# A change to a kernel

A Trainium2 kernel in raw Bass. Each change is traced through the code before it is run; then its result is given, and at the end why.

## The inputs

From the reference program:

~~~python
D_MODEL = 1024
BATCH = 1
SEQ = 256
DEPTH = 2
N_MEM = 256
CONV_WIDTH = D_MODEL
CONV_KERNEL = 31
DIFF_HEADS = 8
DIFF_HEAD_DIM = D_MODEL // DIFF_HEADS // 2
ATTN_WIDTH = DIFF_HEADS * 2 * DIFF_HEAD_DIM
IN_COLS = 2 * CONV_WIDTH + 3 * ATTN_WIDTH + 2 * D_MODEL
Q_BLOCK = 128
ROPE_THETA = 10000.0
X_HEADS = 4
X_HEAD_DIM = D_MODEL // X_HEADS
N_GROUPS = 4
EXPERTS_PER_GROUP = 8
N_EXPERTS = N_GROUPS * EXPERTS_PER_GROUP
TOP_K = 2
EXPERT_FF = D_MODEL // 2
MOE_BLOCK = 128
RMS_EPS = 1e-6
LN_EPS = 1e-5
kernel_name = 'hybrid_conformer_diffattn_hmoe_encoder'
_drawn_inputs = setup_inputs
def setup_inputs(seed: int = 0) -> dict:
    key = jax.random.key(seed)
    ks = iter(jax.random.split(key, 40))
    def w(shape, fan_in):
        return jax.random.normal(next(ks), shape, jnp.float32) * (fan_in ** -0.5)
    def gain(shape):
        return 1.0 + 0.02 * jax.random.normal(next(ks), shape, jnp.float32)
    def small(shape, s):
        return s * jax.random.normal(next(ks), shape, jnp.float32)
    L, D = DEPTH, D_MODEL
    return {
        'x': jax.random.normal(next(ks), (BATCH, SEQ, D), jnp.float32),
        'mem': jax.random.normal(next(ks), (BATCH, N_MEM, D), jnp.float32),
        'positions': jnp.broadcast_to(jnp.arange(SEQ, dtype=jnp.int32), (BATCH, SEQ)),
        'norm_mix_g': gain((L, D)),
        'w_in': w((L, D, IN_COLS), D),
        'conv_dw': w((L, CONV_KERNEL, CONV_WIDTH), CONV_KERNEL),
        'conv_db': small((L, CONV_WIDTH), 0.02),
        'conv_ln_g': gain((L, CONV_WIDTH)),
        'conv_ln_b': small((L, CONV_WIDTH), 0.02),
        'w_conv_out': w((L, CONV_WIDTH, D), CONV_WIDTH),
        'lam_q1': small((L, DIFF_HEAD_DIM), 0.1),
        'lam_k1': small((L, DIFF_HEAD_DIM), 0.1),
        'lam_q2': small((L, DIFF_HEAD_DIM), 0.1),
        'lam_k2': small((L, DIFF_HEAD_DIM), 0.1),
        'subln_g': gain((L, 2 * DIFF_HEAD_DIM)),
        'w_attn_out': w((L, ATTN_WIDTH, D), ATTN_WIDTH),
        'w_out': w((L, D, D), D),
        'norm_mem_g': gain((L, D)),
        'norm_x_g': gain((L, D)),
        'w_xq': w((L, D, D), D),
        'w_xkv': w((L, D, 2 * D), D),
        'w_xo': w((L, D, D), D),
        'norm_ffn_g': gain((L, D)),
        'w_group': w((L, D, N_GROUPS), D),
        'b_group': small((L, N_GROUPS), 0.01),
        'w_router': w((L, D, N_EXPERTS), D),
        'b_router': small((L, N_EXPERTS), 0.01),
        'w1': w((L, N_EXPERTS, D, EXPERT_FF), D),
        'w3': w((L, N_EXPERTS, D, EXPERT_FF), D),
        'w2': w((L, N_EXPERTS, EXPERT_FF, D), EXPERT_FF),
        'final_norm_g': gain((D,)),
    }
def setup_inputs(seed=0):
    import zlib
    import numpy as np
    out = dict(_drawn_inputs(seed))
    spreads = {}
    factors = {'norm_x_g': 5.616, 'b_group': 3.303, 'final_norm_g': 2.925}
    for name, (base, spread) in spreads.items():
        noise = np.random.default_rng([zlib.crc32(name.encode()), seed]).standard_normal(out[name].shape)
        drawn = base * np.exp(spread * noise) if base else spread * noise
        out[name] = __import__('jax').numpy.asarray(drawn.astype(out[name].dtype))
    for name, factor in factors.items():
        out[name] = (out[name] * factor).astype(out[name].dtype)
    return out
~~~

## The kernel

This version passes the check below. Parts that the changes do not touch are left out, as marked.

~~~python
import math
from contextlib import ExitStack
import numpy as np
import concourse.bass as bass
from concourse import mybir
P = 128
F32 = mybir.dt.float32
F32R = mybir.dt.float32r
I32 = mybir.dt.int32
ALU = mybir.AluOpType
ACT = mybir.ActivationFunctionType
AX = mybir.AxisListType
LAYERS = 2
T = 256
TT = T // P
D = 1024
DC = D // P
# ... lines 18 to 22 left out
GROUPS = 4
PER_GROUP = 8
EXPERTS = GROUPS * PER_GROUP
FF = D // 2
FC = FF // P
SLAB = 512
RING = 6
PAIRS = EXPERTS // 2
# ... lines 31 to 36 stand in the diff
K_WR = DC * ROWS
K_RB = K_WR + DC * NR
K_SUB = K_RB + NR
K_LAM = K_SUB + 1
K_XG = K_LAM + 1
NPK = K_XG + DC
C_ID = 0
C_TRI = C_ID + P
C_MEAN = C_TRI + P
C_IOTA = C_MEAN + P
C_THR = C_IOTA + CAP
C_DESC = C_THR + MAX_PASSES - 1
# ... lines 49 to 56 left out
PROD = 3 * TURNS // 2
C_FWD = C_OML + LAYERS
C_INV = C_FWD + 3 * 2 * PROD
C_TAPS = C_INV + 2 * P
NCON = C_TAPS + 2 * PROD
# ... lines 62 to 65 left out
SIN_MAX = 3.1415925
# ... lines 67 to 69 left out
EXTRA_SLOT = 9
FIRST_PAIRS = [(6, 7, 4, 8, 3, 2), (0, 1, 5, EXTRA_SLOT, 6, 7)]
PAIR_SLOTS = [(5, 6, 7, 4, 8, 2), (3, 0, 1, 5, 6, 7), (4, 8, 2, 3, 0, 1)]
KINDS = len(PAIR_SLOTS)
TRIPLES = PAIRS // KINDS
UP_HALF = 4
UPS = 2 * UP_HALF
PER_PAIR = UPS + 4
LAND = 2
QUARTERS = 4
SPLITS = 4
NQ = QUARTERS * len(SLABS)
BANKS = 8
# ... lines 83 to 98 left out
def banks_of_jobs():
    where, used, at = {}, [0] * BANKS, [-1] * BANKS
# ... lines 101 to 105 left out
        elif job in pairs("ct"):
            banks = (0, 2, 3, 4)
        elif job in ("v.2", "v.3") or job.startswith("gate"):
# ... lines 109 to 114 left out
        at[b] = n
# ... lines 116 to 118 left out
WHERE, USED = banks_of_jobs()
EARLY_IN = [sum(WHERE[j][0] == b for j in EARLY_JOBS) for b in range(BANKS)]
UNFREED = ("router0", "router1", "rank", "counts")
def last_quarters():
    at = {}
# ... lines 124 to 133 left out
def bank(job):
    return WHERE[job][0]
def turn(job):
    return WHERE[job][1]
class Chain:
    def __init__(self, eng, sem):
        self.eng, self.sem, self.n = eng, sem, 0
    def note(self, ins):
        ins.then_inc(self.sem, 1)
        self.n += 1
        return self.n
    def after(self, n):
        self.eng.wait_ge(self.sem, n)
    def link(self, ins):
        self.after(self.note(ins))
def constants():
# ... lines 150 to 164 left out
    for t in range(P):
        cos, sin = np.cos(angle * t) * 2 / PERIOD, np.sin(angle * t) * 2 / PERIOD
        back = np.concatenate([cos + sin, sin, -cos])
        c[0:PROD, C_INV + t] = back[0:PROD]
        c[0:PROD, C_INV + P + t] = back[PROD:]
        c[PROD, C_INV + t] = 1.0
# ... lines 171 to 177 stand in the diff
    c[:, C_INVF] = np.exp(step * (p % HALF).astype(np.float32) / np.float32(HALF))
    c[:, C_MLO] = (p // CAP) % 2 == 0
    c[:, C_MHI] = (p // CAP) % 2 == 1
# ... lines 181 to 184 left out
def encoder(nc, consts, x, mem, positions, norm_mix_g, w_in, conv_dw, conv_db, conv_ln_g, conv_ln_b, w_conv_out,
            lam_q1, lam_k1, lam_q2, lam_k2, subln_g, w_attn_out, w_out, norm_mem_g, norm_x_g, w_xq, w_xkv, w_xo,
            norm_ffn_g, w_group, b_group, w_router, b_router, w1, w3, w2, final_norm_g, out):
    with ExitStack() as ctx:
        def sb(name, shape, dt=F32):
            return ctx.enter_context(nc.sbuf_tensor(name, shape, dt))
        def sem(name):
            return ctx.enter_context(nc.semaphore(name))
        ring = sb("ring", [P, RING, DC * SLAB])
        ring_at = nc.sbuf_base - RING * DC * SLAB * 4
        h_u = sb("h_u", [P, 2, TT * D])
        h = h_u[:, 0, :].rearrange("p (s d) -> p s d", s=TT)
        uT = h_u[:, 1, :].rearrange("p (c t) -> p c t", c=DC)
        big = sb("big", [P, 7, DC * T])
        big_at = nc.sbuf_base - 7 * DC * T * 4
        memT = sb("memT", [P, DC, T])
        cst = sb("cst", [P, NCON])
        pk = sb("pk", [P, LAYERS, NPK])
# ... lines 203 to 212 stand in the diff
        operand_bytes = DC * T * 4
        wsplit = nc.alloc_sbuf_tensor_at("weight_split", [P, SPLITS, 2, DC * P], F32R,
                                         offset=ring_at + LAND * DC * SLAB * 4).ap()
        xsplit = nc.alloc_sbuf_tensor_at("operand_split", [P, 4, DC, T], F32R,
                                         offset=ring_at + LAND * DC * SLAB * 4 + SPLITS * quarter_bytes).ap()
# ... lines 218 to 243 left out
        xqT = chunks(4)
        gate_a = chunks(5)
        o_all = big[:, 6, :].rearrange("p (s e) -> p s e", s=ATTN_STEPS)
# ... lines 247 to 254 stand in the diff
        rb = cur[:, K_RB:K_SUB]
        sub_col = cur[:, K_SUB:K_SUB + 1]
        neglam = cur[:, K_LAM:K_LAM + 1]
        expert_gain = cur[:, K_XG:NPK]
# ... lines 259 to 269 left out
        E = wk(0, 2, 2, T)
# ... lines 271 to 277 left out
        ss = small[:, 82:84]
# ... lines 279 to 289 left out
        roff = [0]
        def rt(*shape):
            n = int(np.prod(shape))
            a = rbuf[:, roff[0]:roff[0] + n]
            roff[0] += n
            if len(shape) == 1:
                return a
# ... lines 297 to 325 stand in the diff
        spread = rt(TT, 2, 2, CAP)
        xe = rt(DC, 2 * CAP)
        up_t = rt(FC, 2, CAP)
        y_sb = sqo[:].rearrange("p g e -> p (g e)")
        rbuf = tail
        roff[0] = 0
# ... lines 332 to 334 left out
        up_in = [sem(f"up_slabs_landed_kind_{t}") for t in range(KINDS)]
        down_in = [sem(f"down_slabs_landed_kind_{t}") for t in range(KINDS)]
        first_up_in = [sem(f"up_slabs_landed_pair_{n}") for n in range(2)]
        first_down_in, second_down_in = sem("down_slabs_landed_pair_0"), [sem(f"down_halves_{k}_landed_pair_1") for k in range(2)]
        last_up_in = [sem(f"last_up_halves_{k}_landed") for k in range(2)]
        last_down_in = [sem(f"last_down_halves_{k}_landed") for k in range(2)]
        mixer_done = sem("mixer_buffers_free")
        slab_in = [sem(f"dense_slab_landed_{i}") for i in range(LAND)]
        freed = sem("expert_slots_freed")
        ident_in, cst_in, x_in, par_in, pos_in, mem_in, lam_in, sub_in, router_in = (sem(n) for n in (
            "identity_in", "consts_in", "x_in", "params_in", "pos_in", "mem_in", "lambdas_in", "subln_in", "router_params_in"))
        st_rows, st_pk, st_mss, st_mvar, st_msq, st_mn, st_mt, st_mg = (sem("setup_" + n) for n in (
            "rows_turned", "rows_kept", "mem_squares", "mem_variance", "mem_root", "mem_normed", "mem_turned",
            "mem_kept"))
        st_ang, st_cs, st_dot, st_exp, st_ch = (sem("setup_" + n) for n in (
            "angles", "sincos", "lambda_dots", "lambda_exps", "vector_chain"))
# ... lines 351 to 356 stand in the diff
                "up_first_half", "up_done", "up_out", "up_turned", "silu_ready", "hidden_ready", "down_done", "down_out"))
        added = [sem(f"moe_added_{s}") for s in range(TT)]
        fin_g, fin_ss, fin_var, fin_sq, fin_ch, fin_out, out_done = (sem("final_" + n) for n in (
            "gain_in", "squares", "variance", "root", "chain", "rows_ready", "stored"))
        each = {}
        def layered(count, name):
            made = sem(name)
            each[made.num] = count
            return made
        unread = [sum(WHERE[j][0] == b for j in UNFREED) for b in range(BANKS)]
        full = [layered(USED[b], f"bank_full_{b}") for b in range(BANKS)]
        free = [layered(USED[b] - unread[b], f"bank_free_{b}") for b in range(BANKS)]
        dch, ach = sem("vector_chain"), sem("scalar_chain")
# ... lines 370 to 373 left out
        m_hi, xo_hi = (layered(4, n) for n in ("merged_high", "cross_high"))
        conv_hi_ready, conv_lo_ready = (layered(1, n) for n in ("conv_high_ready", "conv_low_ready"))
        n_ss, n_var, n_root, n_inv, n_ready, n_turned, n_ready_act = (layered(c, "norm_" + n) for c, n in (
            (4 * TT, "squares"), (3, "variance"), (3, "root"), (3, "root_inverse"), (2, "first_rows_ready"),
# ... lines 378 to 383 stand in the diff
        v_ready = layered(4, "v_ready")
        s_full, nm_ready, a_ready, at_full, at_ready = (layered(ATTN_STEPS, "attn_" + n) for n in (
            "scores", "max_ready", "mix_ready", "mix_turned", "mix_columns"))
        exp_ready = layered(2 * ATTN_STEPS, "attn_exp_ready")
# ... lines 388 to 393 left out
        h_ready = layered(8, "h_ready")
# ... lines 395 to 397 left out
        r_diff, r_exp, r_gap, r_gexp, r_mask, rank_ready = (layered(1, "router_" + n) for n in (
# ... lines 399 to 402 left out
        def slab_source(name, L):
            kind, half = name[:-1], int(name[-1])
# ... lines 405 to 441 left out
        def _(sp):
# ... lines 443 to 450 left out
            def up(L, i, j, at, landed):
                sp.dma_start(up_slot(at), up_source((w1, w3)[j % 2], L, 2 * i + j // 2)).then_inc(landed, 16)
            def up_half(L, i, j, at, k, landed):
                cs = slice(k * DC // 2, (k + 1) * DC // 2)
                sp.dma_start(up_slot(at)[:, cs, :],
                             up_source((w1, w3)[j % 2], L, 2 * i + j // 2)[:, cs, :]).then_inc(landed, 16)
# ... lines 457 to 461 left out
            def pair(L, i, kind, after_last=False):
                n = sp.snap(m)
                at = PAIR_SLOTS[kind]
                if after_last:
                    sp.wait_ge(freed, n * PER_PAIR + PER_PAIR + UPS)
                else:
                    sp.wait_ge(freed, n * PER_PAIR + UPS)
                up(L, i, 0, at[0], up_in[kind])
                if not after_last:
                    sp.wait_ge(freed, n * PER_PAIR + PER_PAIR)
                up(L, i, 1, at[1], up_in[kind])
                up(L, i, 2, at[2], up_in[kind])
                if not after_last:
                    sp.wait_ge(freed, n * PER_PAIR + PER_PAIR + UPS)
                up(L, i, 3, at[3], up_in[kind])
                if after_last:
                    sp.wait_ge(freed, n * PER_PAIR + 2 * PER_PAIR)
                for e in range(2):
                    down(L, i, e, at[4 + e], down_in[kind])
                sp.reg_add(m, m, 1)
            def third_pair(L, i):
                n = sp.snap(m)
                at = PAIR_SLOTS[i]
                sp.wait_ge(freed, n * PER_PAIR + UPS)
                up(L, i, 0, at[0], up_in[i])
                up(L, i, 1, at[1], up_in[i])
                sp.wait_ge(freed, n * PER_PAIR + PER_PAIR)
                up(L, i, 2, at[2], up_in[i])
                up(L, i, 3, at[3], up_in[i])
                sp.wait_ge(freed, n * PER_PAIR + PER_PAIR + UPS)
# ... lines 492 to 494 left out
            def last_pair(L):
                n, i = sp.snap(m), PAIRS - 1
                at = PAIR_SLOTS[0]
                sp.wait_ge(freed, n * PER_PAIR + PER_PAIR)
                for j in range(3):
                    up_half(L, i, j, at[j], 0, last_up_in[0])
                sp.wait_ge(freed, n * PER_PAIR + PER_PAIR + UP_HALF)
# ... lines 502 to 504 left out
                sp.wait_ge(freed, n * PER_PAIR + PER_PAIR + UPS)
# ... lines 506 to 510 left out
            def first_pairs(L, due):
                zero, one = FIRST_PAIRS
# ... lines 513 to 516 left out
                sp.wait_ge(*due(full[bank("px3")], turn("px3")))
                up(L, 0, 3, zero[3], first_up_in[0])
                sp.wait_ge(*due(w_lo, NQ))
                up(L, 1, 1, one[1], first_up_in[1])
                sp.wait_ge(*due(w_used, NQ - 2))
                down(L, 0, 0, zero[4], first_down_in)
# ... lines 523 to 531 stand in the diff
                    for e in range(2):
                        down_half(L, 1, e, one[4 + e], k, second_down_in[k])
                if L:
                    sp.reg_add(m, m, 2)
            for L in range(LAYERS):
                due = layer_counts(L)
                n_pair = sp.snap(m)
                for n, name in enumerate(SLABS):
                    if n < LAND:
                        if L:
                            sp.wait_ge(freed, n_pair * PER_PAIR + PER_PAIR)
# ... lines 543 to 547 left out
                    if L == 0 and n == 1:
                        sp.dma_start(cst[:, P:NCON], consts[:, P:NCON]).then_inc(cst_in, 16)
# ... lines 550 to 560 left out
                sp.sem_inc(np_seen, 1)
# ... lines 562 to 572 left out
            for s in range(TT):
                for half in range(HALVES):
                    cols = slice(half * SLAB, (half + 1) * SLAB)
                    sp.wait_ge(fin_out, HALVES * s + half + 1)
                    sp.dma_start(out[0, s * P:(s + 1) * P, cols], uN[:, s, cols]).then_inc(out_done, 16)
            sp.wait_ge(out_done, 16 * TT * HALVES)
# ... lines 579 to 626 left out
        def _(act):
# ... lines 628 to 655 left out
            for L in range(LAYERS):
# ... lines 657 to 691 left out
                def turned(kind, dst, row, j):
                        b = bank(f"{kind}{j}")
                        act.wait_ge(*due(full[b], turn(f"{kind}{j}")))
                        for c in range(2):
                            ins = act.activation(dst[:, 2 * j + c, :], ps[:, b, c * T:(c + 1) * T], ACT.Copy,
                                                 scale=par[:, 2 * j + c, row:row + 1])
                            if c == 0:
                                ins.then_inc(n_turned, 1)
                            else:
                                ins.then_inc(free[b], 1)
# ... lines 702 to 762 left out
                def silu_columns():
                    for j in range(4):
                        b = bank(f"ct{j}")
                        act.wait_ge(*due(full[b], turn(f"ct{j}")))
                        for c in range(2):
                            n = 2 * j + c
                            ins = act.activation(conv[:, n, :], ps[:, b, c * T:(c + 1) * T], ACT.Silu,
# ... lines 770 to 795 left out
                for s in range(ATTN_STEPS + 1):
                    if s < ATTN_STEPS:
# ... lines 798 to 801 left out
                        for c in range(2):
                            ins = act.activation(E[:, s % 2, c, :], ps[:, score_banks(s) + c, 0:T], ACT.Exp,
# ... lines 804 to 917 left out
            for s in range(TT):
                act.wait_ge(added[s], act.snap(u))
                act.activation(uT[:, s * FC:(s + 1) * FC, :].rearrange("p c t -> p (c t)"), h_sum(s), ACT.Square,
                               accum_out=ss[:, s:s + 1]).then_inc(fin_ss, 1)
                act.wait_ge(fin_var, s + 1)
                act.activation(ss[:, s:s + 1], ss[:, s:s + 1], ACT.Sqrt).then_inc(fin_sq, 1)
        @block.vector
        def _(dve):
            sc = Chain(dve, st_ch)
            dve.wait_ge(st_mss, TT)
            dve.tensor_scalar(mss, mss, 1.0 / D, RMS_EPS, ALU.mult, ALU.add).then_inc(st_mvar, 1)
# ... lines 929 to 931 left out
            for s in range(TT):
                dve.tensor_scalar(mem_diag[:, s, :], ident, mss[:, s:s + 1], None, ALU.mult).then_inc(st_mn, 1)
# ... lines 934 to 936 left out
            dve.sem_inc(st_pk, 1)
            def keep_mem(j):
                dve.wait_ge(st_mt, j + 1)
                dve.tensor_copy(memT[:, 2 * j:2 * j + 2, :],
                                ps[:, 2 + j, :].rearrange("p (c t) -> p c t", c=2)).then_inc(st_mg, 1)
# ... lines 942 to 947 stand in the diff
                sc.link(dve.tensor_scalar(ang, posf, cst[:, C_INVF:C_INVF + 1], None, ALU.mult))
                kk = wk(1536, 2, T)
                sc.link(dve.tensor_scalar(kk[:, 1, :], ang, 1.0 / (2 * math.pi), 0.0, ALU.mult, ALU.add))
                sc.link(dve.tensor_scalar(kk[:, 0, :], ang, 1.0 / (2 * math.pi), 0.25, ALU.mult, ALU.add))
# ... lines 952 to 958 left out
                ins = dve.tensor_scalar(red, red, SIN_MAX, -SIN_MAX, ALU.min, ALU.max)
                ins.then_inc(st_ang, 1)
            def lambda_dots():
# ... lines 962 to 966 left out
                dve.tensor_reduce(small[:, 104:108], lp, AX.X, ALU.add).then_inc(st_dot, 1)
# ... lines 968 to 981 left out
            for L in range(LAYERS):
                due = layer_counts(L)
                low_done = [0]
                def low_to(q):
                    for k in range(low_done[0], min(q, NQ)):
                        dve.wait_ge(*due(w_hi, k + 1))
                        dve.tensor_tensor(split_quarter(k, 1), landed_quarter(k), split_quarter(k, 0).bitcast(F32),
                                          ALU.subtract).then_inc(w_lo, 1)
# ... lines 990 to 1009 left out
                def turned(kind, dst, row, j):
                        job = f"{kind}{j}"
                        dve.wait_ge(*due(full[bank(job)], turn(job)))
                        dve.tensor_tensor(dst[:, 2 * j:2 * j + 2, :], both(job), bcast(job, 2 * j, row),
                                          ALU.mult).then_inc(free[bank(job)], 1)
                def low(job, dst, c, n, have, scale, ready):
                    hi, lo = (d[:, c:c + n, :] for d in dst)
                    at = c % 2
# ... lines 1018 to 1049 left out
                def gated(j):
                    job, s, half = f"a.{j}", j % 2, j // 2
# ... lines 1052 to 1192 left out
                def add_to_h(kind, base, jobs=range(4)):
                    for j in jobs:
                        job, s, half = f"{kind}{j}", j % 2, j // 2
                        low_ahead(job)
                        dve.wait_ge(*due(full[bank(job)], turn(job)))
                        hs = h[:, s, half * SLAB:(half + 1) * SLAB]
                        dve.tensor_tensor(hs, hs, ps[:, bank(job), :], ALU.add).then_inc(h_ready, 1)
                        dve.wait_ge(*due(h_ready, base + j + 1))
                        dve.sem_inc(free[bank(job)], 1)
                dve.wait_ge(*due(merged_ready, 4))
                dve.sem_inc(mixer_done, 1)
# ... lines 1204 to 1220 left out
                def px_out(hd):
                    job = f"px{hd}"
                    dve.wait_ge(*due(full[bank(job)], turn(job)))
# ... lines 1224 to 1226 left out
                    dve.tensor_tensor(lo, both(job), hi.bitcast(F32), ALU.subtract).then_inc(xo_ready, 1)
                    dve.wait_ge(*due(xo_ready, hd + 1))
                    dve.sem_inc(free[bank(job)], 1)
# ... lines 1230 to 1240 left out
                px_out(2)
                px_out(3)
                add_to_h("xo.", 4, (0, 1))
# ... lines 1244 to 1297 stand in the diff
                    if n is not None:
                        dve.wait_ge(xg_done, n)
                        dve.wait_ge(spread_ready, n * 2)
                    dve.tensor_tensor(sel, two(rank, i).unsqueeze(3).to_broadcast([P, TT, 2, CAP]),
                                      iota.unsqueeze(1).unsqueeze(1).to_broadcast([P, TT, 2, CAP]),
                                      ALU.is_equal).then_inc(sel_ready, 1)
# ... lines 1304 to 1311 left out
                def pair_tokens(n):
                    dve.wait_ge(xg_done, n + 1)
                    dve.tensor_tensor(xe, ps[:, 0, :].rearrange("p (c s) -> p c s", c=DC),
                                      expert_gain.unsqueeze(2).to_broadcast([P, DC, 2 * CAP]),
                                      ALU.mult).then_inc(xe_ready, 1)
# ... lines 1317 to 1325 left out
                def pair_two_on(i):
                    n = dve.snap(u)
                    pair_tail(n)
# ... lines 1329 to 1337 stand in the diff
                ch.link(dve.tensor_scalar(cnt1, cnt1, float(D), None, ALU.mult))
                ch.link(dve.tensor_tensor(thr7, cst[:, C_THR:C_THR + MAX_PASSES - 1],
                                          cnt1.to_broadcast([P, MAX_PASSES - 1]), ALU.is_lt))
                ch.link(dve.tensor_reduce(cnt1, thr7, AX.X, ALU.add))
                dve.tensor_scalar(npass_i[:], cnt1, 1.0, None, ALU.add).then_inc(rank_ready, 1)
                dve.wait_ge(*due(rank_ready, 1))
                dve.sem_inc(np_ready, 1)
# ... lines 1345 to 1351 stand in the diff
                pair_tail(dve.snap(u))
                pair_tail(dve.snap(u), more=False)
                passes = dve.value_load(npass_i[0:1, 0:1], min_val=1, max_val=MAX_PASSES)
# ... lines 1355 to 1361 stand in the diff
                        pair_ahead(dve.snap(u) + 1, 1)
                        with dve.Fori(0, PAIRS - 2) as i:
                            pair_two_on(i)
                        pair_tail(dve.snap(u))
# ... lines 1366 to 1371 left out
            for s in range(TT):
                dve.wait_ge(fin_ss, s + 1)
                dve.tensor_scalar(ss[:, s:s + 1], ss[:, s:s + 1], 1.0 / D, RMS_EPS, ALU.mult, ALU.add).then_inc(fin_var, 1)
# ... lines 1375 to 1381 left out
        def _(pe):
# ... lines 1383 to 1412 left out
            for L in range(LAYERS):
                due = layer_counts(L)
                def begin(job):
                    if turn(job) > 1:
                        pe.wait_ge(*due(free[bank(job)], turn(job) - 1))
                    return ps[:, bank(job), :]
# ... lines 1419 to 1496 left out
                def turn_norm(kind, src, jobs=range(4)):
                    for j in jobs:
                        job = f"{kind}{j}"
                        turn_rows(begin(job), src, j).then_inc(full[bank(job)], 1)
# ... lines 1501 to 1659 left out
                def xvalues(hd):
# ... lines 1661 to 1668 left out
                    last.then_inc(full[bank(f"px{hd}")], 1)
# ... lines 1670 to 1688 left out
                def route(ks):
                    for s in range(TT):
                        dst = begin(f"router{s}")
                        for k in ks:
                            if s == 0 and k % 2 == 0:
                                pe.wait_ge(*due(free[bank(f"nf{k // 2}")], turn(f"nf{k // 2}")))
                                if k % 4 == 2:
                                    pe.wait_ge(*due(n_turned, k // 4 + 1))
                            last = pe.matmul(dst[:, 0:NR], uT[:, k, s * P:(s + 1) * P], wr[:, k, :],
                                             start=(k == 0), stop=(k == DC - 1))
                        if ks[-1] == DC - 1:
                            last.then_inc(full[bank(f"router{s}")], 1)
                def route_first_half(c):
                    if c == 0:
                        pe.wait_ge(*due(h_ready, 6))
                        turn_norm("nf", h, (0, 1))
# ... lines 1705 to 1733 stand in the diff
                        for s in range(TT):
                            last = pe.matmul(ps[:, 0, c * 2 * CAP:(c + 1) * 2 * CAP], uN[:, s, c * P:(c + 1) * P],
# ... lines 1736 to 1741 stand in the diff
                        last = pe.transpose(ps[:, 2, s * P:(s + 1) * P],
                                            spread[:, s].rearrange("p e w s -> p (e w s)"), ident)
                    last.then_inc(gt_done, 1)
                def first_tokens():
                    n = pe.snap(u)
# ... lines 1747 to 1755 stand in the diff
                            e = j // 2
                            last = pe.matmul(ps[CAP * j:CAP * (j + 1), 1, :], xe[:, k, e * CAP:(e + 1) * CAP],
                                             up_slot(slots[j])[:, k, :], start=(k == 0), stop=(k == DC - 1),
# ... lines 1759 to 1765 stand in the diff
                    pe.wait_ge(up_done, n + 1)
                    pe.sem_inc(freed, UPS - UP_HALF)
# ... lines 1768 to 1773 left out
                def down_product(n, slots, landed):
                    pe.wait_ge(upt_ready, n + 1)
                    for f in range(FC):
                        if f % 2 == 0:
                            pe.wait_ge(*landed[f // 2])
                        for j in range(4):
                            e, half = j // 2, j % 2
# ... lines 1781 to 1785 left out
                    pe.sem_inc(freed, PER_PAIR - UPS)
                def scatter(n):
                    pe.wait_ge(y_out, n + 1)
                    for s in range(TT):
                        for half in range(HALVES):
                            last = pe.matmul(ps[:, 4 + 2 * s + half, :], scat[:, half, s * P:(s + 1) * P], y_sb,
# ... lines 1792 to 1800 stand in the diff
                    if more:
                        gather(n + 1, 1)
                    down_product(n, slots, downs)
                    if more:
                        turn_spread(n + 1)
                    scatter(n)
# ... lines 1807 to 1810 left out
                def last_pair():
                    c = pe.snap(ends)
                    pair(PAIR_SLOTS[0], [(last_up_in[k], c * 64 + 64) for k in range(2)],
                         [(last_down_in[k], c * 32 + 32) for k in range(2)], more=False)
# ... lines 1815 to 1823 stand in the diff
                        kind_pair(kind)
                pe.wait_ge(*due(rank_ready, 1))
                passes = pe.value_load(npass_i[0:1, 0:1], min_val=1, max_val=MAX_PASSES)
# ... lines 1827 to 1851 left out
~~~

## The check

Each version is built for the chip and then run in the instruction-level simulator with its race detector on. The run must end, and the outputs must be finite and agree with the reference within bounds. A version can fail by a data race, a semaphore race, a deadlock, NaN or inf, wrong values, a read of memory that it has not written, or a refusal by the build. The simulator fills memory that was never written with NaN and refuses most reads of bytes that still belong to an earlier tile.

## Change 1, to the kernel above

~~~diff
--- before.py
+++ after.py
@@ -31,6 +31,9 @@
 CAP = 32
 MAX_PASSES = T // CAP
 HALVES = D // SLAB
+TOP = 8
+BIG = 3e38
+HUGE = 1e38
 R_LNG, R_LNB, R_MIX, R_MEM, R_X, R_FFN = range(6)
 ROWS = 6
 NR = GROUPS + EXPERTS
@@ -171,7 +174,7 @@
     for k in range(KERN):
         re, im = np.cos(angle * k), -np.sin(angle * k)
         c[k, C_TAPS:C_TAPS + 2 * PROD] = np.concatenate([re, im - re, re + im])
-    c[:, C_IOTA:C_IOTA + CAP] = np.arange(CAP)
+    c[:, C_IOTA:C_IOTA + CAP] = (np.arange(CAP) + 1) / D
     c[:, C_THR:C_THR + MAX_PASSES - 1] = CAP * np.arange(1, MAX_PASSES)
     c[:, C_DESC:C_DESC + EXPERTS] = EXPERTS - np.arange(EXPERTS)
     step = np.float32(-math.log(10000.0))
@@ -203,10 +206,12 @@
         cur = sb("cur", [P, NPK])
         rope_cs = sb("rope_cs", [P, 2, T])
         work = sb("work", [P, 2304])
+        work_at = nc.sbuf_base - 2304 * 4
         small = sb("small", [P, 224])
         mem_diag = work[:, 2048 - TT * P:2048].rearrange("p (s t) -> p s t", s=TT)
         npass_i = sb("npass_i", [P, 1], I32)
         sqo = sb("sqo", [P, ATTN_STEPS // 4, P])
+        rank_sums = sb("rank_sums", [P, 2, P], F32R)
         tail = sb("tail", [P, 2 * T + SLAB + FC * 2 * CAP])
         ps = ctx.enter_context(nc.psum_tensor("ps", [P, 8, SLAB], F32))
         quarter_bytes = 2 * DC * P * 4
@@ -247,8 +252,7 @@
         uN = rows(6)
         memN = rows(3)
         ident = cst[:, C_ID:C_ID + P]
-        tri = cst[:, C_TRI:C_TRI + P]
-        mean_m = cst[:, C_MEAN:C_MEAN + P]
+        tri, mean_m = rank_sums[:, 0], rank_sums[:, 1]
         iota = cst[:, C_IOTA:C_IOTA + CAP]
         par = cur[:, 0:K_WR].rearrange("p (c r) -> p c r", c=DC)
         wr = cur[:, K_WR:K_RB].rearrange("p (c n) -> p c n", c=DC)
@@ -297,29 +301,28 @@
             names = "abcd"[:len(shape)]
             return a.rearrange(f"p ({' '.join(names)}) -> p {' '.join(names)}",
                                **{k: s for k, s in zip(names[:-1], shape[:-1])})
-        logit = rt(TT, NR)
-        m_g = rt(TT)
+        picked_r = nc.alloc_sbuf_tensor_at("picked", [P, TT, EXPERTS], F32R, offset=work_at).ap()
+        picked = picked_r.bitcast(F32)
+        roff[0] += TT * EXPERTS
+        logit = rt(TT, TOP - GROUPS + NR)
+        lg = logit[:, :, TOP - GROUPS:TOP]
+        best_g = rt(TT, TOP)
+        left_g = rt(TT, TOP)
         d_g = rt(TT, GROUPS)
         e_g = rt(TT, GROUPS)
         g_w = rt(TT)
-        eq_g = rt(TT, GROUPS)
-        oh_g = rt(TT, GROUPS)
-        mx_g = rt(TT)
+        off_g = rt(TT, GROUPS)
         masked = rt(TT, EXPERTS)
-        top1 = rt(TT)
-        top2 = rt(TT)
-        first = rt(TT, EXPERTS)
-        mx_e = rt(TT)
-        oh1 = rt(TT, EXPERTS)
-        oh2 = rt(TT, EXPERTS)
+        best_e = rt(TT, 4 * TOP)
+        top1, top2 = best_e[:, :, 0], best_e[:, :, 4]
+        left_e = rt(TT, EXPERTS)
         gap = rt(TT)
         e_gap = rt(TT)
         w_1 = rt(TT)
         w_2 = rt(TT)
         tok_w = rt(TT, EXPERTS)
-        tok_w2 = rt(TT, EXPERTS)
-        picked = rt(TT, EXPERTS)
         rank = rt(TT, EXPERTS)
+        assert roff[0] <= 1024
         rbuf = work[:, 1024:2304]
         roff[0] = 0
         sel = rt(TT, 2, CAP)
@@ -351,6 +354,7 @@
         taps_landed = sem("conv_taps_landed")
         row_taken, h_taken = sem("layer_first_rows_taken"), sem("layer_other_rows_taken")
         np_ready, np_seen = sem("passes_ready"), sem("passes_seen")
+        xg_half, xe_half = sem("first_gathered_half"), sem("first_tokens_half")
         sel_ready, spread_ready, xg_done, gt_done, xe_ready, scat_ready, up_half, up_done, up_out, upt_done, silu_ready, \
             upt_ready, y_done, y_out = (sem("moe_" + n) for n in (
                 "select_ready", "spread_ready", "gathered", "spread_turned", "tokens_ready", "scatter_ready",
@@ -378,6 +382,7 @@
             (2, "columns_ready"), (2 + TT, "other_rows_ready")))
         sig_ready, glu_ready, taps_ready, conv_y, ln_out = (layered(4, n) for n in (
             "glu_sigmoid_ready", "glu_ready", "conv_taps_transformed", "conv_rows_ready", "ln_silu_ready"))
+        n_first, h_kept = layered(1, "norm_first_column_ready"), layered(1, "h_kept_in_psum")
         ln_var, ln_root, ln_y = layered(1, "ln_variance"), layered(1, "ln_root"), layered(TT, "ln_scaled")
         qraw_ready, rope_ready = (layered(8, n) for n in ("rope_raw_ready", "rope_ready"))
         swap_in = [layered(4 * 4 * 16, f"rope_halves_swapped_{i}") for i in range(2)]
@@ -523,9 +528,11 @@
                 sp.wait_ge(*due(w_used, NQ))
                 down(L, 0, 1, zero[5], first_down_in)
                 up(L, 1, 2, one[2], first_up_in[1])
-                sp.wait_ge(*due(full[bank("rank")], turn("rank")))
+                sp.wait_ge(*due(full[bank("router1")], turn("router1")))
+                up_half(L, 1, 3, one[3], 1, first_up_in[1])
+                sp.wait_ge(*due(h_kept, 1))
                 sp.wait_ge(*due(n_ready_act, 2 + TT))
-                up(L, 1, 3, one[3], first_up_in[1])
+                up_half(L, 1, 3, one[3], 0, first_up_in[1])
                 n = sp.snap(m) + 2 if L else 0
                 for k in range(2):
                     sp.wait_ge(freed, n * PER_PAIR + (k + 1) * UP_HALF)
@@ -942,6 +949,7 @@
             def rope_angles():
                 dve.wait_ge(pos_in, 16)
                 dve.wait_ge(cst_in, 16)
+                sc.note(dve.tensor_copy(rank_sums[:], cst[:, C_TRI:C_TRI + 2 * P].rearrange("p (w n) -> p w n", w=2)))
                 posf = wk(256, T)
                 ang, turns, red = posf, wk(512, 2, T), wk(512, 2, T)
                 sc.link(dve.tensor_copy(posf, work[:, 0:T].bitcast(I32)))
@@ -1244,54 +1252,52 @@
                 low_ahead("xo.2")
                 turned("nf", uT, R_FFN, 0)
                 add_to_h("xo.", 4, (2, 3))
-                turned("nf", uT, R_FFN, 2)
+                b = bank("nf2")
+                dve.wait_ge(*due(full[b], turn("nf2")))
+                for c in range(2):
+                    k = DC // 2 + c
+                    ins = dve.tensor_scalar(uT[:, k, :], ps[:, b, c * T:(c + 1) * T], par[:, k, R_FFN:R_FFN + 1], None, ALU.mult)
+                    if c == 0:
+                        ins.then_inc(n_first, 1)
+                    else:
+                        ins.then_inc(free[b], 1)
                 variance(2)
                 inverse(2)
                 def over(a, n):
                     return a.unsqueeze(2).to_broadcast([P, TT, n])
-                def desc(n):
-                    return cst[:, C_DESC + EXPERTS - n:C_DESC + EXPERTS].unsqueeze(1).to_broadcast([P, TT, n])
+                ch.note(dve.memset(logit[:, :, 0:TOP - GROUPS], -BIG))
+                ch.note(dve.memset(best_g, BIG))
+                ch.link(dve.memset(best_e, BIG))
                 for s in range(TT):
                     dve.wait_ge(*due(full[bank(f"router{s}")], turn(f"router{s}")))
+                    n = ch.note(dve.scalar_tensor_tensor(logit[:, s, TOP - GROUPS:], ps[:, bank(f"router{s}"), 0:NR],
+                                                         ss[:, s:s + 1], rb, ALU.mult, ALU.add))
+                ch.after(n)
+                ch.link(dve.tensor_reduce(best_g[:, :, 0], lg, AX.X, ALU.max))
                 for s in range(TT):
-                    ch.link(dve.scalar_tensor_tensor(logit[:, s, :], ps[:, bank(f"router{s}"), 0:NR],
-                                                     ss[:, s:s + 1], rb, ALU.mult, ALU.add))
-                lg = logit[:, :, 0:GROUPS]
-                ch.link(dve.tensor_reduce(m_g, lg, AX.X, ALU.max))
-                dve.tensor_tensor(d_g, lg, over(m_g, GROUPS), ALU.subtract).then_inc(r_diff, 1)
-                ch.link(dve.tensor_tensor(eq_g, lg, over(m_g, GROUPS), ALU.is_equal))
-                ch.link(dve.tensor_tensor(eq_g, eq_g, desc(GROUPS), ALU.mult))
-                ch.link(dve.tensor_reduce(mx_g, eq_g, AX.X, ALU.max))
-                ch.link(dve.tensor_tensor(oh_g, eq_g, over(mx_g, GROUPS), ALU.is_equal))
-                ch.link(dve.tensor_scalar(oh_g, oh_g, -1.0, 1e30, ALU.add, ALU.mult))
+                    n = ch.note(dve.match_replace(left_g[:, s, :], best_g[:, s, :], logit[:, s, 0:TOP], BIG))
+                dve.tensor_tensor(d_g, lg, over(best_g[:, :, 0], GROUPS), ALU.subtract).then_inc(r_diff, 1)
+                ch.after(n)
+                ch.link(dve.tensor_scalar(off_g, left_g[:, :, TOP - GROUPS:], HUGE, -1e30, ALU.is_lt, ALU.mult))
+                ch.link(dve.tensor_tensor(masked.rearrange("p s (g e) -> p s g e", g=GROUPS),
+                                          logit[:, :, TOP:].rearrange("p s (g e) -> p s g e", g=GROUPS),
+                                          off_g.unsqueeze(3).to_broadcast([P, TT, GROUPS, PER_GROUP]), ALU.add))
                 for s in range(TT):
-                    ch.link(dve.tensor_tensor(masked[:, s, :].rearrange("p (g e) -> p g e", g=GROUPS),
-                                              logit[:, s, GROUPS:NR].rearrange("p (g e) -> p g e", g=GROUPS),
-                                              oh_g[:, s, :].unsqueeze(2).to_broadcast([P, GROUPS, PER_GROUP]), ALU.add))
-                for top, oh in ((top1, oh1), (top2, oh2)):
-                    ch.link(dve.tensor_reduce(top, masked, AX.X, ALU.max))
-                    ch.link(dve.tensor_tensor(first, masked, over(top, EXPERTS), ALU.is_equal))
-                    ch.link(dve.tensor_tensor(first, first, desc(EXPERTS), ALU.mult))
-                    ch.link(dve.tensor_reduce(mx_e, first, AX.X, ALU.max))
-                    ch.link(dve.tensor_tensor(oh, first, over(mx_e, EXPERTS), ALU.is_equal))
-                    if oh is oh1:
-                        ch.link(dve.scalar_tensor_tensor(masked, oh1, -3e30, masked, ALU.mult, ALU.add))
-                dve.tensor_tensor(picked, oh1, oh2, ALU.add).then_inc(r_mask, 1)
+                    n = ch.note(dve.max(best_e[:, s, ::4], masked[:, s, :]))
+                ch.after(n)
+                for s in range(TT):
+                    n = ch.note(dve.match_replace(left_e[:, s, :], best_e[:, s, 0:TOP], masked[:, s, :], BIG))
                 dve.tensor_tensor(gap, top2, top1, ALU.subtract).then_inc(r_gap, 1)
+                ch.after(n)
+                dve.tensor_scalar(picked_r, left_e, HUGE, None, ALU.is_ge).then_inc(r_mask, 1)
                 dve.wait_ge(*due(r_exp, 1))
                 ch.link(dve.tensor_reduce(g_w, e_g, AX.X, ALU.add))
                 ch.link(dve.reciprocal(g_w, g_w))
-                dve.wait_ge(*due(r_gexp, 1))
-                ch.link(dve.tensor_scalar(w_1, e_gap, 1.0, None, ALU.add))
-                ch.link(dve.reciprocal(w_1, w_1))
-                ch.link(dve.tensor_tensor(w_1, w_1, g_w, ALU.mult))
-                ch.link(dve.tensor_tensor(w_2, w_1, e_gap, ALU.mult))
                 rkb = ps[:, bank("rank"), :]
+                dve.wait_ge(*due(r_mask, 1))
                 dve.wait_ge(*due(full[bank("rank")], turn("rank")))
-                ch.link(dve.tensor_scalar(rank, rkb[:, 0:TT * EXPERTS].rearrange("p (s e) -> p s e", s=TT), float(D), 1.0,
-                                          ALU.mult, ALU.add))
-                ch.link(dve.tensor_tensor(rank, rank, picked, ALU.mult))
-                ch.link(dve.tensor_scalar(rank, rank, -1.0, None, ALU.add))
+                ch.link(dve.scalar_tensor_tensor(rank, rkb[:, 0:TT * EXPERTS].rearrange("p (s e) -> p s e", s=TT), 1.0 / D,
+                                                 picked, ALU.add, ALU.mult))
                 def two(tokens, i):
                     return tokens[:, :, 2 * i:2 * i + 2] if isinstance(i, int) else tokens[:, :, bass.ds(i * 2, 2)]
                 def pair_select(n, i):
@@ -1329,9 +1335,26 @@
                     pair_select(n + 2, i + 2)
                     pair_spread(n + 2, i + 2)
                 pair_select(None, 0)
-                ch.link(dve.tensor_tensor(tok_w, oh1, over(w_1, EXPERTS), ALU.mult))
-                ch.link(dve.tensor_tensor(tok_w2, oh2, over(w_2, EXPERTS), ALU.mult))
-                ch.link(dve.tensor_tensor(tok_w, tok_w, tok_w2, ALU.add))
+                dve.wait_ge(*due(r_gexp, 1))
+                ch.link(dve.tensor_scalar(w_1, e_gap, 1.0, None, ALU.add))
+                ch.link(dve.reciprocal(w_1, w_1))
+                ch.link(dve.tensor_tensor(w_1, w_1, g_w, ALU.mult))
+                ch.link(dve.tensor_tensor(w_2, w_1, e_gap, ALU.mult))
+                for s in range(TT):
+                    n = ch.note(dve.tensor_scalar(tok_w[:, s, :], masked[:, s, :], top1[:, s:s + 1], w_1[:, s:s + 1],
+                                                  ALU.is_equal, ALU.mult))
+                ch.after(n)
+                for s in range(TT):
+                    n = ch.note(dve.scalar_tensor_tensor(tok_w[:, s, :], tok_w[:, s, :], w_2[:, s:s + 1], picked[:, s, :],
+                                                         ALU.max, ALU.mult))
+                ch.after(n)
+                def token_half(part):
+                    cs = slice(part * DC // 2, (part + 1) * DC // 2)
+                    at = slice(part * DC * CAP, (part + 1) * DC * CAP)
+                    return dve.tensor_tensor(xe[:, cs, :], ps[:, 0, at].rearrange("p (c s) -> p c s", c=DC // 2),
+                                             expert_gain[:, cs].unsqueeze(2).to_broadcast([P, DC // 2, 2 * CAP]), ALU.mult)
+                dve.wait_ge(xg_half, L + 1)
+                token_half(0).then_inc(xe_half, 1)
                 dve.wait_ge(*due(full[bank("counts")], turn("counts")))
                 ch.link(dve.tensor_reduce(cnt1, ps[:, bank("counts"), 0:EXPERTS], AX.X, ALU.max))
                 pair_spread(dve.snap(u), 0, again=False)
@@ -1345,7 +1368,8 @@
                 def pair_ahead(n, i):
                     pair_select(n, i)
                     pair_spread(n, i)
-                pair_tokens(dve.snap(u))
+                dve.wait_ge(xg_done, dve.snap(u) + 1)
+                token_half(1).then_inc(xe_ready, 1)
                 pair_ahead(dve.snap(u) + 1, 1)
                 with dve.Fori(0, PAIRS - 2) as i:
                     pair_two_on(i)
@@ -1355,7 +1379,7 @@
                 with dve.If(passes > 1):
                     with dve.Fori(1, passes) as _p:
                         dve.drain()
-                        dve.tensor_scalar(rank, rank, -float(CAP), None, ALU.add)
+                        dve.tensor_scalar(rank, rank, -float(CAP) / D, None, ALU.add)
                         dve.drain()
                         pair_ahead(dve.snap(u), 0)
                         pair_tokens(dve.snap(u))
@@ -1705,29 +1729,50 @@
                     if c == 2:
                         pe.wait_ge(*due(cur_ready, 2))
                         route(range(DC // 2))
+                def keep_rows(s, half):
+                    return pe.matmul(ps[:, 4 + 2 * s + half, :], ident, h[:, s, half * SLAB:(half + 1) * SLAB],
+                                     start=True, stop=True)
+                def turn_last(s):
+                    pe.wait_ge(*due(h_ready, 7 + s))
+                    for j in (2, 3):
+                        dst = begin(f"nf{j}") if s == 0 else ps[:, bank(f"nf{j}"), :]
+                        for c in range(2):
+                            last = pe.transpose(dst[:, c * T + s * P:c * T + (s + 1) * P],
+                                                h[:, s, (2 * j + c) * P:(2 * j + c + 1) * P], ident)
+                        if s == TT - 1:
+                            last.then_inc(full[bank(f"nf{j}")], 1)
+                def route_last():
+                    dst = [ps[:, bank(f"router{s}"), :] for s in range(TT)]
+                    ready = ((n_first, 1), (n_turned, 2), (free[bank("nf2")], turn("nf2")), (free[bank("nf3")], turn("nf3")))
+                    for n, k in enumerate((4, 6, 5, 7)):
+                        pe.wait_ge(*due(*ready[n]))
+                        for s in range(TT):
+                            last = pe.matmul(dst[s][:, 0:NR], uT[:, k, s * P:(s + 1) * P], wr[:, k, :], start=False, stop=(n == 3))
+                            if n == 3:
+                                last.then_inc(full[bank(f"router{s}")], 1)
                 row_jobs("xo.", "xo1", (2, 3), xo_s, route_first_half)
+                turn_last(0)
                 settle()
-                pe.wait_ge(*due(h_ready, 8))
-                turn_norm("nf", h, (2, 3))
-                route(range(DC // 2, DC))
-                for s in range(TT):
-                    for half in range(HALVES):
-                        pe.matmul(ps[:, 4 + 2 * s + half, :], ident, h[:, s, half * SLAB:(half + 1) * SLAB],
-                                  start=True, stop=True)
+                keep_rows(0, 0)
+                turn_last(1)
+                keep_rows(0, 1)
+                route_last()
+                keep_rows(1, 0)
+                keep_rows(1, 1).then_inc(h_kept, 1)
                 def again(count, idle):
                     for _ in range(count):
                         pe.matmul(ps[:, idle, :], ident, cst[:, 0:SLAB], start=True, stop=True)
-                again(2, bank("nf3"))
+                again(1, bank("nf3"))
                 pe.wait_ge(*due(r_mask, 1))
                 dst = ps[:, bank("rank"), :]
-                pe.matmul(dst[:, 0:EXPERTS], tri, picked[:, 0, :], start=True, stop=True)
-                pe.matmul(dst[:, EXPERTS:2 * EXPERTS], tri, picked[:, 1, :], start=True, stop=False)
-                pe.matmul(dst[:, EXPERTS:2 * EXPERTS], mean_m, picked[:, 0, :], start=False,
+                pe.matmul(dst[:, 0:EXPERTS], tri, picked_r[:, 0, :], start=True, stop=True)
+                pe.matmul(dst[:, EXPERTS:2 * EXPERTS], tri, picked_r[:, 1, :], start=True, stop=False)
+                pe.matmul(dst[:, EXPERTS:2 * EXPERTS], mean_m, picked_r[:, 0, :], start=False,
                           stop=True).then_inc(full[bank("rank")], 1)
-                pe.matmul(ps[:, bank("counts"), 0:EXPERTS], mean_m, picked[:, 0, :], start=True, stop=False)
-                pe.matmul(ps[:, bank("counts"), 0:EXPERTS], mean_m, picked[:, 1, :], start=False,
+                pe.matmul(ps[:, bank("counts"), 0:EXPERTS], mean_m, picked_r[:, 0, :], start=True, stop=False)
+                pe.matmul(ps[:, bank("counts"), 0:EXPERTS], mean_m, picked_r[:, 1, :], start=False,
                           stop=True).then_inc(full[bank("counts")], 1)
-                def gather(n, part):
+                def gather(n, part, first=False):
                     if part == 0:
                         pe.wait_ge(sel_ready, n + 1)
                     for c in range(part * DC // 2, (part + 1) * DC // 2):
@@ -1736,6 +1781,8 @@
                                              sel[:, s].rearrange("p e s -> p (e s)"), start=(s == 0), stop=(s == TT - 1))
                     if part == 1:
                         last.then_inc(xg_done, 1)
+                    elif first:
+                        last.then_inc(xg_half, 1)
                 def turn_spread(n):
                     pe.wait_ge(spread_ready, n * 2 + 2)
                     for s in range(TT):
@@ -1747,9 +1794,17 @@
                     gather(n, 0)
                     gather(n, 1)
                     turn_spread(n)
-                def up_product(n, slots, landed):
-                    pe.wait_ge(xe_ready, n + 1)
+                def up_product(n, slots, landed, first=False):
+                    if first:
+                        pe.wait_ge(xe_half, L + 1)
+                    else:
+                        pe.wait_ge(xe_ready, n + 1)
                     for k in range(DC):
+                        if first and k == DC // 2:
+                            pe.wait_ge(up_half, n + 1)
+                            pe.sem_inc(freed, UP_HALF)
+                            gather(n, 1)
+                            pe.wait_ge(xe_ready, n + 1)
                         if k % (DC // 2) == 0:
                             pe.wait_ge(*landed[k // (DC // 2)])
                         for j in range(4):
@@ -1759,7 +1814,7 @@
                                              skip_group_check=True)
                         if k == DC // 2 - 1:
                             last.then_inc(up_half, 1)
-                        if k == DC // 2:
+                        if k == DC // 2 and not first:
                             pe.wait_ge(up_half, n + 1)
                             pe.sem_inc(freed, UP_HALF)
                     last.then_inc(up_done, 1)
@@ -1792,9 +1847,13 @@
                                              start=False, stop=True, skip_group_check=True)
                         last.then_inc(added[s], 1)
                     pe.reg_add(u, u, 1)
-                def pair(slots, ups, downs, more=True):
+                def pair(slots, ups, downs, more=True, first=False):
                     n = pe.snap(u)
-                    up_product(n, slots, ups)
+                    if first:
+                        gather(n, 0, first)
+                    up_product(n, slots, ups, first)
+                    if first:
+                        turn_spread(n)
                     if more:
                         gather(n + 1, 0)
                     turn_up(n)
@@ -1815,9 +1874,8 @@
                     pe.reg_add(ends, ends, 1)
                 again(1, bank("router1"))
                 pe.wait_ge(*due(n_ready_act, 4))
-                first_tokens()
-                pair(FIRST_PAIRS[0], [(first_up_in[0], L * 64 + 64)] * 2, [(first_down_in, L * 32 + 32)] * 2)
-                pair(FIRST_PAIRS[1], [(first_up_in[1], L * 64 + 64)] * 2, [(second_down_in[k], L * 32 + 32) for k in range(2)])
+                pair(FIRST_PAIRS[0], [(first_up_in[0], L * 64 + 64)] * 2, [(first_down_in, L * 32 + 32)] * 2, first=True)
+                pair(FIRST_PAIRS[1], [(first_up_in[1], L * 80 + 80)] * 2, [(second_down_in[k], L * 32 + 32) for k in range(2)])
                 kind_pair(2)
                 with pe.Fori(1, TRIPLES) as _i:
                     for kind in range(KINDS):
~~~

### Trace

1. The hunks, in order.
- Constants `TOP`, `BIG`, `HUGE`; `C_IOTA` becomes `(j+1)/D`.
- New SBUF: `rank_sums` (F32R), `work_at`, `picked_r` placed at `work_at`; `tri`, `mean_m` move to `rank_sums`; new router tiles.
- New semaphores `xg_half`, `xe_half`, `n_first`, `h_kept`.
- SP: the load into `one[3]` (slot `EXTRA_SLOT`) is split in two `up_half` DMAs with new waits.
- DVE: copy into `rank_sums`; `nf2` read per column; router by `max` and `match_replace`; new `rank`, `tok_w`; `token_half(0)`, `token_half(1)` in place of `pair_tokens`; pass step `-CAP/D`.
- PE: `keep_rows`, `turn_last`, `route_last`; rank and counts matmuls on `picked_r`; the first pair interleaves `gather` with `up_product`; `first_up_in[1]` threshold 80.

2. PSUM bank 0 in the first pair, `n = 0`, `L = 0`. PE runs `gather(n, 0, first)`: `c = 0..3` writes `ps[:, 0, c*64:(c+1)*64]`, columns 0 to 255, and increments `xg_half` to 1. DVE passes `dve.wait_ge(xg_half, L + 1)` and `token_half(0)` reads `at = slice(0, 256)`, then increments `xe_half`. PE waits `xe_half >= 1` at the head of `up_product`, so the read of columns 0 to 255 is complete before `gather(n, 1)` at `k == 4` writes columns 256 to 511. That pair of accesses is ordered by `pe.wait_ge(xe_half, L + 1)`.

3. Second half. `gather(0, 1)` increments `xg_done` to 1. DVE waits `xg_done >= 1`, `token_half(1)` reads columns 256 to 511 and increments `xe_ready`. PE waits `xe_ready >= 1` before `k = 4`. The later `gather(n + 1, 0)` comes after that wait, so bank 0 is free for it. `token_half(1)` writes `xe[:, 4:8]` while matmuls `k = 0..3` read only `xe[:, 0:4]`, and those finished at `up_half`. Each `start=True` in `gather` clears written-bits of bank 0, but each `c` group closes (`s = 0, 1`) before the next opens. The up group stays open in bank 1, which `gather` does not write.

4. Can `sel` be overwritten while `gather(0, 1)` reads it? `pair_ahead(u + 1, 1)` calls `pair_select(1, 1)`, which has `dve.wait_ge(xg_done, n)` with `n = 1`. The overwrite follows the gather. `gather(n, 1)` has no `sel_ready` wait, but part 0 took it.

5. Is there a wait cycle? DVE order: `token_half(0)`, counts, `pair_spread(0, again=False)`, pass count, `xg_done` wait, `token_half(1)`. PE needs `spread_ready >= 2` only in `turn_spread`, after `up_product`. PE in `up_product` needs `first_up_in[0] >= 64`, whose DMAs wait on `full[bank("px3")]` and earlier events. SP waits `h_kept` (PE, before the rank matmuls) and `n_ready_act >= 4`, which PE itself awaits before the pair. `pair_spread(1)` may wait on `gt_done`, produced by `turn_spread(0)` after `xe_ready`, which DVE has already raised. No cycle appears in the printed lines; the body of `pair_spread` is left out.

6. Counts. `first_up_in[1]` receives `up` for `j = 1`, `j = 2`, two halves for `j = 3`, and `j = 0` in left-out lines: the old 64 meant four DMAs, now five, 80 per layer; `L*80 + 80` gives 80 and 160, the full count each time. `freed` still gains `UP_HALF` once per pair: at `first and k == 4`, or in the `not first` branch. `xg_half`, `xe_half` gain 1 per layer and are awaited at `L + 1`. `free[bank("nf2")]` still gains one increment, on `c == 1`. That increment covers the `c == 0` read only through `n_first`, which `route_last` waits for first.

7. The earlier DMA into slot 9. Half 1 now goes out after `full[bank("router1")]`, which follows the last reads of `uT`; half 0 goes out after `h_kept` and `n_ready_act >= 4`, which follow the PE reads of `h` in `keep_rows` and the scaling of rows. This fits slot 9 overlaying `h_u`, half 0 on `h` and half 1 on `uT`, each `TT*D = 2048` floats, together `DC*SLAB = 4096`. `up_slot` is left out. `then_inc(h_kept, 1)` sits on the last matmul, and the Trainium skill, page "PSUM — Partial Sum Buffer", states that matmuls start and complete in program order and that an increment attached to the producing instruction, as it is here, fires on its completion. The writers of `uT` precede the `route_last` waits.

8. `keep_rows` moved earlier: which banks does it take, and are they free? It writes banks 4, 5, 6, 7. `keep_rows(0, 0)` writes bank 4 after `h_ready >= 7` and `settle()`, before `h_ready >= 8` and before `nf2`, `nf3` are read. It reads `h[:, 0, 0:512]`, added at `h_ready = 5`. `keep_rows(0, 1)` reads the half added at 7, after the wait for 8. If `xo.3`, `nf*` or a router job held bank 4 or 5, the write would clash. Most of the bank assignment (lines 101 to 105 and 109 to 114) is left out. Banks 6 and 7 are written after all four `route_last` waits. The router banks stay unread until later and were disjoint from 4 to 7 before.

9. `route_last` drops the wait on `free[bank("nf2")]` before `k = 4` in favour of `n_first`; `k = 6` waits `n_turned >= 2`, the value the old `k // 4 + 1` gave; `k = 5`, `k = 7` wait on the `free` counts. `start=False` continues the groups opened at `k = 0`; the transposes go to the `nf` banks.

10. Router values. `best_g[:, s]` holds the maximum and seven `BIG`; `logit[:, s, 0:8]` holds four `-BIG` and four group logits, so only the maximum is replaced by `BIG`. `off_g` is 0 there and `-1e30` elsewhere. `best_e[:, s, ::4]` gets eight values at 0, 4, ..., 28; `[0:8]` holds `top1`, `top2` and six `BIG`. `picked` marks two experts. `tok_w = max(eq*w_1, w_2)*picked` with `w_1 >= w_2` gives `w_1` and `w_2`. All values stay finite. `gap` reads `best_e` after `ch.after(n)` on the `max` calls.

11. Rank arithmetic. The old code used `D*rkb + 1`, so `rkb = count/D`. New `rank = (count + 1)/D * picked`, compared with `(j + 1)/1024`; multiples of 2^-10 are exact, unpicked gives 0 and matches nothing; after `-CAP/D` it is negative. Operands 0, 1 and 1/1024 survive F32R.

12. New operands. `picked_r` is written as F32R by DVE before `r_mask`; PE and the DVE `rank` step both wait on `r_mask`. Its 64 floats at `work[:, 0:64]` are skipped by `roff`. Sum of tiles: 64+80+16+16+8+8+2+8+64+64+64+8+64+64 = 530, below 1024. `rank_sums` is written after `cst_in >= 16`, and the following `sc.link` waits for count 2 by the printed lines, covering it. F32R matmuls write 32 columns from partition 0; the Trainium skill does not say whether the build limits that shape or a strided `max` output. SBUF grows by 1 KiB per partition; the total cannot be formed.

13. Weighing. Counts agree, values follow, no cycle was found. The riskiest new access is `token_half(0)` against `gather(n, 1)` in bank 0, closed by `pe.wait_ge(xe_half, L + 1)`. Open risks are the banks under the early `keep_rows`, a build refusal of the new operand forms or space, and the alias of `picked_r` over `work`. The forecast is a pass.

Verdict before the run: it passes the check (chance of passing: 62 in 100).

### Result

The version passed the check. It also gave the right result on a Trainium2 chip.

## Why change 1 passed

A near version read memory that it had not written, or went out of bounds:

~~~text
RuntimeError: Attempt to read data for sbuf tensor cst (id: 10) accessed memory that's potentially conflicting with
  - rank_sums_53 (line 255, 
~~~

From that version to this one:

~~~diff
--- before.py
+++ after.py
@@ -203,5 +203,4 @@
         memT = sb("memT", [P, DC, T])
         cst = sb("cst", [P, NCON])
-        cst_at = nc.sbuf_base - NCON * 4
         pk = sb("pk", [P, LAYERS, NPK])
         cur = sb("cur", [P, NPK])
@@ -213,4 +212,5 @@
         npass_i = sb("npass_i", [P, 1], I32)
         sqo = sb("sqo", [P, ATTN_STEPS // 4, P])
+        rank_sums = sb("rank_sums", [P, 2, P], F32R)
         tail = sb("tail", [P, 2 * T + SLAB + FC * 2 * CAP])
         ps = ctx.enter_context(nc.psum_tensor("ps", [P, 8, SLAB], F32))
@@ -253,5 +253,4 @@
         memN = rows(3)
         ident = cst[:, C_ID:C_ID + P]
-        rank_sums = nc.alloc_sbuf_tensor_at("rank_sums", [P, 2, P], F32R, offset=cst_at + C_TRI * 4).ap()
         tri, mean_m = rank_sums[:, 0], rank_sums[:, 1]
         iota = cst[:, C_IOTA:C_IOTA + CAP]
@@ -304,5 +303,6 @@
                                **{k: s for k, s in zip(names[:-1], shape[:-1])})
         picked_r = nc.alloc_sbuf_tensor_at("picked", [P, TT, EXPERTS], F32R, offset=work_at).ap()
-        picked = rt(TT, EXPERTS)
+        picked = picked_r.bitcast(F32)
+        roff[0] += TT * EXPERTS
         logit = rt(TT, TOP - GROUPS + NR)
         lg = logit[:, :, TOP - GROUPS:TOP]
@@ -950,5 +950,5 @@
                 dve.wait_ge(pos_in, 16)
                 dve.wait_ge(cst_in, 16)
-                sc.note(dve.tensor_copy(rank_sums, cst[:, C_TRI:C_TRI + 2 * P].rearrange("p (w n) -> p w n", w=2)))
+                sc.note(dve.tensor_copy(rank_sums[:], cst[:, C_TRI:C_TRI + 2 * P].rearrange("p (w n) -> p w n", w=2)))
                 posf = wk(256, T)
                 ang, turns, red = posf, wk(512, 2, T), wk(512, 2, T)
~~~

The weakest place was the pair of new F32R operands for the rank and counts matmuls, because a second tensor laid over live bytes changes which name owns them. The message reports only a potential conflict between `cst` and `rank_sums`; read with the check's statement on bytes that belong to another tile, it gives this rule: the simulator refuses most reads, under one tensor, of bytes last written under another.

The near version placed `rank_sums` at `cst_at + C_TRI * 4`, over columns 128 to 383 of `cst`. After the `tensor_copy` into `rank_sums` those bytes belonged to it, and the message names a read of `cst` conflicting with `rank_sums`. The reader is not named; it is likely `pe.matmul(ps[:, idle, :], ident, cst[:, 0:SLAB], start=True, stop=True)` in `again`, whose columns 0 to 511 span that range.

This version has `rank_sums = sb("rank_sums", [P, 2, P], F32R)`: 1024 bytes per partition of its own, so `cst` keeps one owner and `again` reads what the DMA wrote.

The other overlay holds by the same rule. DVE writes `picked_r`, and `picked = picked_r.bitcast(F32)` reads it under that tensor, while `roff[0] += TT * EXPERTS` keeps the router tiles off those 64 floats. The near version's `picked = rt(TT, EXPERTS)` would likely read them through `work`; no run shows that fault, since the message names only `cst`.

The trace in hindsight. Step 12 came nearest: it named the writers of `rank_sums` and `picked_r` and the `roff` skip, but never checked the read of `cst[:, 0:SLAB]` in `again`, which the separate buffer keeps legal. Step 13 ranked bank 0 first instead.

Step 6 is false in "covers the `c == 0` read only through `n_first`": both reads sit on the in-order VectorE queue; `n_first` orders the write of `uT[:, 4]` before its matmul.

Steps 5, 7 and 8 rested on left-out lines (`pair_spread`, `up_slot`, bank assignment); the slot 9 overlay was a guess. The "count 2" of step 12 holds only if no left-out line uses `sc` before `rope_angles`; the `sc.link` covers the copy at any count. The result settles the early `keep_rows` banks, the F32R and strided `max` operands, space and the `picked_r` alias.

To carry over. When a change gives an operand a second dtype by placing a tensor over existing SBUF bytes, list every later read of those bytes, filler matmuls included, and check that each uses the tensor that last wrote them, through a bitcast or a buffer of its own.
